# A change to a kernel

A Trainium2 kernel in raw Bass. Each change is traced through the code before it is run; then its result is given, and at the end why.

## The inputs

From the reference program:

~~~python
D_MODEL = 1024
BATCH = 1
SEQ = 1024
DEPTH = 2
N_MIXERS = 2
N_HEADS = 8
HEAD_DIM = 64
V_DIM = 2 * HEAD_DIM
Q_BLOCK = 128
ROPE_THETA = 10000.0
CONV_WIDTH = 3
D_FF = 2816
RMS_EPS = 1e-5
N_ATTN_LAYERS = (DEPTH + N_MIXERS - 1) // N_MIXERS
N_CONV_LAYERS = (DEPTH + N_MIXERS - 2) // N_MIXERS
kernel_name = 'hybrid_diffattn_shortconv_encoder'
_drawn_inputs = setup_inputs
def setup_inputs(seed: int = 0) -> dict:
    key = jax.random.key(seed)
    ks = jax.random.split(key, 24)
    def nrm(k, shape, scale):
        return jax.random.normal(k, shape, dtype=jnp.float32) * scale
    NA, NC, L = N_ATTN_LAYERS, N_CONV_LAYERS, DEPTH
    x = nrm(ks[0], (BATCH, SEQ, D_MODEL), 1.0)
    positions = jnp.broadcast_to(jnp.arange(SEQ, dtype=jnp.int32), (BATCH, SEQ))
    return {
        'x': x,
        'positions': positions,
        'attn_norm_g': 1.0 + nrm(ks[1], (NA, D_MODEL), 0.02),
        'attn_w_qkv': nrm(ks[2], (NA, D_MODEL, 3 * D_MODEL), D_MODEL ** -0.5),
        'attn_lambda_q1': nrm(ks[3], (NA, HEAD_DIM), 0.1),
        'attn_lambda_k1': nrm(ks[4], (NA, HEAD_DIM), 0.1),
        'attn_lambda_q2': nrm(ks[5], (NA, HEAD_DIM), 0.1),
        'attn_lambda_k2': nrm(ks[6], (NA, HEAD_DIM), 0.1),
        'attn_subln_g': 1.0 + nrm(ks[7], (NA, V_DIM), 0.02),
        'attn_w_o': nrm(ks[8], (NA, D_MODEL, D_MODEL), D_MODEL ** -0.5),
        'conv_norm_g': 1.0 + nrm(ks[9], (NC, D_MODEL), 0.02),
        'conv_w_in': nrm(ks[10], (NC, D_MODEL, 3 * D_MODEL), D_MODEL ** -0.5),
        'conv_w': nrm(ks[11], (NC, CONV_WIDTH, D_MODEL), CONV_WIDTH ** -0.5),
        'conv_w_out': nrm(ks[12], (NC, D_MODEL, D_MODEL), D_MODEL ** -0.5),
        'ffn_norm_g': 1.0 + nrm(ks[13], (L, D_MODEL), 0.02),
        'ffn_w_up': nrm(ks[14], (L, D_MODEL, 2 * D_FF), D_MODEL ** -0.5),
        'ffn_conv_w': nrm(ks[15], (L, CONV_WIDTH, 2 * D_FF), CONV_WIDTH ** -0.5),
        'ffn_conv_b': nrm(ks[16], (L, 2 * D_FF), 0.02),
        'ffn_w_down': nrm(ks[17], (L, D_FF, D_MODEL), D_FF ** -0.5),
        'final_norm_g': 1.0 + nrm(ks[18], (D_MODEL,), 0.02),
    }
def setup_inputs(seed=0):
    import zlib
    import numpy as np
    out = dict(_drawn_inputs(seed))
    spreads = {}
    factors = {'attn_lambda_q2': 35.789,
     'attn_subln_g': 2.86,
     'conv_norm_g': 2.721,
     'ffn_norm_g': 2.842,
     'ffn_conv_b': 2.929,
     'final_norm_g': 8.422}
    for name, (base, spread) in spreads.items():
        noise = np.random.default_rng([zlib.crc32(name.encode()), seed]).standard_normal(out[name].shape)
        drawn = base * np.exp(spread * noise) if base else spread * noise
        out[name] = __import__('jax').numpy.asarray(drawn.astype(out[name].dtype))
    for name, factor in factors.items():
        out[name] = (out[name] * factor).astype(out[name].dtype)
    return out
~~~

## The kernel

This version passes the check below. Parts that the changes do not touch are left out, as marked.

~~~python
from contextlib import ExitStack
import numpy as np
import concourse.bass as bass
from concourse import mybir
F32 = mybir.dt.float32
F32R = mybir.dt.float32r
I32 = mybir.dt.int32
ALU = mybir.AluOpType
ACT = mybir.ActivationFunctionType
AX_X = mybir.AxisListType.X
P = 128
D = 1024
S = 1024
KT = D // P
HALF = 512
DFF = 2816
FT = DFF // P
HEADS = 8
HD = 64
VD = 2 * HD
QT = S // P
# ... lines 22 to 44 left out
KP = KT // 2
# ... lines 46 to 52 left out
def wait(eng, sem, value):
    if isinstance(value, int) and value <= 0:
        return
    eng.wait_ge(sem, value)
def build(nc, x_in, positions, weights, ups, params_in, consts_in, lams_in, out):
    ctx = ExitStack()
    with ctx:
        def sb(name, shape, dt=F32, stack=ctx):
            return stack.enter_context(nc.sbuf_tensor(name, shape, dt))
        def sem(name):
            return ctx.enter_context(nc.semaphore(name))
        q_dram = [nc.dram_tensor(f"q{w}_scratch", (HEADS, P, S), F32, kind="Internal").ap() for w in ("h", "l")]
        k_dram = [nc.dram_tensor(f"k{w}_scratch", (HEADS, P, S), F32, kind="Internal").ap() for w in ("h", "l")]
        v_dram = [nc.dram_tensor(f"v{w}_scratch", (HEADS, P, S), F32, kind="Internal").ap() for w in ("h", "l")]
# ... lines 67 to 77 left out
        K = 1024
        XR = (nc.sbuf_base + 63) // 64 * 64
        AR = XR + 32 * K
        ER = AR + 168 * K
        def at(name, shape, where, dt=F32):
            return nc.alloc_sbuf_tensor_at(name, shape, dt, offset=where)
        X = at("X", [P, KT, S], XR)
        XGh = at("XGh", [P, KT, S], AR, F32R)
        XGl = at("XGl", [P, KT, S], AR + 32 * K, F32R)
        cu = at("cu", [P, S + 2], AR + 64 * K)
        R = at("R", [P, S], AR + 80 * K)
        Yh = at("Yh", [P, KT, S], AR + 84 * K, F32R)
        Yl = at("Yl", [P, KT, S], AR + 116 * K, F32R)
        Xr = at("Xr", [P, 4, S], XR + 16 * K, F32R)
        sq = at("sq", [P, 2, S], AR + 152 * K)
        acc = at("acc", [P, S], AR + 160 * K)
        Wst = [at(f"Wst{t}", [P, 2, 1024], ER + 8 * K * t, F32R) for t in range(2)]
        pos_land = at("pos_land", [P, S], AR + 72 * K, I32)
        W_more = at("W_more", [P, 2, 1024], AR + 40 * K, F32R)
        Wraw_more = at("Wraw_more", [P, 1024], AR + 44 * K)
        Wraw = [at(f"Wraw{t}", [P, 1024], ER + 8 * K * t + 4 * K) for t in range(2)]
        XB = [at(f"XB{t}", [P, 2, 7, HALF], AR + 28 * K * t, F32R) for t in range(KP)]
        XBf = [at(f"XBf{t}", [P, 2, 7, HALF], AR + 28 * K * t) for t in range(KP)]
        U1 = [at(f"U1_{t}", [P, 2, 4, HALF], AR + w * K, F32R) for t, w in enumerate((152, 112))]
        U1f = [at(f"U1f_{t}", [P, 2, 4, HALF], AR + w * K) for t, w in enumerate((152, 112))]
        U2 = [at(f"U2_{t}", [P, 2, 3, HALF], AR + w * K, F32R) for t, w in enumerate((140, 128))]
        U2f = [at(f"U2f_{t}", [P, 2, 3, HALF], AR + w * K) for t, w in enumerate((140, 128))]
        rawg = at("rawg", [P, S + 2], XR + 4 * K)
        rawv = at("rawv", [P, S + 2], XR + 4 * K + 4160)
        sP1, sP5, sU2 = (at(f"sP{t}", [P, HALF], XR + 4 * K + 8320 + 2 * K * t) for t in range(3))
        Tg = at("Tg", [P, S], XR + 10 * K + 8320)
        Tv = at("Tv", [P, S], XR + 14 * K + 8320)
        FR = at("FR", [P, S], XR + 28 * K)
        S4f = at("S4f", [P, HALF], ER + 16 * K)
        U2h_first = at("U2h_first", [P, 3, HALF], ER, F32R)
        U2l_first = at("U2l_first", [P, HALF], ER + 6 * K, F32R)
        h_rest = [0, 8, 16, 24, 92] + [36 + 8 * t for t in range(7)] + [92 + 8 * t for t in range(7)]
        h_at = [[144, 152, 160] + h_rest, [116, 124, 132] + h_rest]
        Hs = [[at(f"H{l}_{t}", [P, 2, S], AR + w * K, F32R) for t, w in enumerate(h_at[l])] for l in range(2)]
        Hf = [[at(f"Hf{l}_{t}", [P, S], AR + w * K + 4 * K) for t, w in enumerate(h_at[l])] for l in range(2)]
        y_at = [(140, 144), (148, 152), (156, 160), (164, 84), (88, 92), (96, 100), (104, 108), (128, 132)]
        y_last = (3, 4, 5, 6, 0, 1, 2, 7)
        Ys = [[at(f"Y{t}_{w}", [P, S], AR + where * K, F32R) for w, where in enumerate(y_at[t])] for t in range(KT)]
        Yf = [at(f"Yf{t}", [P, S], AR + y_at[t][1] * K) for t in range(KT)]
# ... lines 122 to 124 left out
        q_hl, k_hl, v_hl = ([Yh[:, t, :], Yl[:, t, :]] for t in range(3))
        P0 = [X[:, 0, :], X[:, 1, :]]
        P1_last = at("P1_last", [P, S], AR + 148 * K)
# ... lines 128 to 134 left out
        KK, QQ, VV = head_tiles(XGh, Xr, Yh, Yl)
        def is_first(h):
            return isinstance(h, int) and h == 0
        def is_last(h):
            return isinstance(h, int) and h == HEADS - 1
# ... lines 140 to 146 stand in the diff
        ot = osb
        dg = at("dg", [P, HALF], ER + 16 * K)[:, :]
# ... lines 149 to 155 stand in the diff
        def gcol(norm, kt):
            return par[:, C_NORM + norm * KT + kt:C_NORM + norm * KT + kt + 1]
        w_in = [sem("w_in0"), sem("w_in1")]
        w_hi, w_lo, tile_done = sem("w_hi"), sem("w_lo"), sem("tile_done")
        y_head = sem("y_head_read")
        x_in_sem = [sem(f"x_in{k}") for k in range(KT)]
        x_again = [sem(f"x_again{k}") for k in range(2)]
        x_st = [sem(f"x_stored{k}") for k in range(KT)]
        h_in = [sem(f"h_in{k}") for k in range(8)]
        par_in = sem("par_in")
        small_in, ones_set, pos_in = sem("small_in"), sem("ones_set"), sem("pos_in")
        lam_ch = sem("lam_ch")
        stored = sem("stored")
        N = [dict(x=sem(f"n{n}_x_final"), hi=sem(f"n{n}_hi"), lo=sem(f"n{n}_lo"), sq=sem(f"n{n}_sq"),
                  used=sem(f"n{n}_sq_used")) for n in range(5)]
        sum_done, sum_read, r_made, first_s3 = sem("norm_sum"), sem("norm_sum_read"), sem("norm_r"), sem("first_s3")
        G = [dict(cp=sem(f"g{l}_copied"), t=sem(f"g{l}_t_made")) for l in range(3)]
        final_out, last_half = sem("final_out"), sem("last_half")
        v_out, rot_read, rot_sum = sem("v_out"), sem("rot_read"), sem("rot_sum")
        vt_done, q_out, k_out = sem("vt_done"), sem("q_out"), sem("k_out")
        q_st, k_st, v_st = sem("q_stored"), sem("k_stored"), sem("v_stored")
        tab, sin_done = sem("rotary_tables"), sem("sin_done")
        lam_sum, lam_exp, lam_done = sem("lam_sum"), sem("lam_exp"), sem("lam_done")
        k_in, q_in, v_in = sem("k_landed"), sem("q_landed"), sem("v_landed")
        kh_made, kl_made, qh_made, ql_made = sem("kh_made"), sem("kl_made"), sem("qh_made"), sem("ql_made")
# ... lines 181 to 187 stand in the diff
        yh_made, yl_made = sem("yh_made"), sem("yl_made")
        cu_made, ct_mid, ct_made = sem("cu_made"), sem("ct_mid"), sem("ct_made")
        cy_made, cy_st, cyh, cyl = sem("cy_made"), [sem(f"cy_stored{t}") for t in range(2)], sem("cyh_made"), sem("cyl_made")
        y_in = [sem(f"y_in{t}") for t in range(KT - 2)]
        F = {k: sem(f"ffn_{k}") for k in ("a0", "a1", "b0", "b1", "sums", "hi", "lo", "mm", "out", "ev", "rn", "mid",
# ... lines 193 to 196 left out
        def load_tile(eng, n, s, cols=1024):
            wait(eng, tile_done, n - 1)
            eng.dma_start(Wraw[s][:, 0:cols], weights[bass.ds(n, 1), :, 0:cols].rearrange("a p n -> p (a n)")
                          ).then_inc(w_in[s], 16)
        def split_hi(act, n_half, s, cols=1024, more=False):
            act.wait_ge(w_in[s], 16 * (n_half + 1))
            w, raw = (W_more, Wraw_more) if more else (Wst[s], Wraw[s])
            act.activation(w[:, 0, 0:cols], raw[:, 0:cols], ACT.Copy).then_inc(w_hi, 1)
        def split_lo(pool, n, s, cols=1024, more=False):
            pool.wait_ge(w_hi, n + 1)
            w, raw = (W_more, Wraw_more) if more else (Wst[s], Wraw[s])
            pool.tensor_tensor(w[:, 1, 0:cols], raw[:, 0:cols], w[:, 0, 0:cols].bitcast(F32), ALU.subtract
# ... lines 209 to 215 left out
        def products(pe, ps, wh, wl, mh, ml, first, last):
            for w, m, begin in ((wh, mh, first), (wh, ml, False), (wl, mh, False)):
                for h in range(2):
                    ins = pe.matmul(ps[:, h * HALF:(h + 1) * HALF], w, m[:, h * HALF:(h + 1) * HALF],
                                    start=begin, stop=last and w is wl)
            return ins
        def full_job(pe, n, s, ps_slot, mh, ml, ready=None, head=False, more=False):
            pe.wait_ge(w_lo, n + 1)
            w = W_more if more else Wst[s]
            for kt in range(KT):
                if ready is not None:
                    pe.wait_ge(ready[0], kt + 1)
                    pe.wait_ge(ready[1], kt + 1)
                c = slice(kt * P, (kt + 1) * P)
                ins = products(pe, slot(ps_slot), w[:, 0, c], w[:, 1, c], mh[:, kt, :], ml[:, kt, :],
                               kt == 0, kt == KT - 1)
                if head and kt == KT - 3:
                    ins.then_inc(y_head, 1)
            ins.then_inc(tile_done, 1)
        def square_sum(pe, n):
            src = X[:, 0, :] if 0 < n < 4 else acc[:, :]
            pe.wait_ge(N[n]["used"], KT - 1)
            for h in range(2):
                ins = pe.matmul(slot(3)[:, h * HALF:(h + 1) * HALF], ones[:, :], src[:, h * HALF:(h + 1) * HALF],
                                start=True, stop=True)
            ins.then_inc(sum_done, 1)
# ... lines 242 to 246 left out
        def norm_hi(act, n, kt):
            x_ready(act, n, kt)
            act.activation(XGh[:, kt, :], X[:, kt, :], ACT.Copy, scale=gcol(n, kt)).then_inc(N[n]["hi"], 1)
        def norm_square(act, n, kt):
            x_ready(act, n, kt)
            wait(act, N[n]["used"], kt - 2)
# ... lines 253 to 258 left out
        def norm_lo(dve, n, kt):
            dve.wait_ge(N[n]["hi"], kt + 1)
            dve.scalar_tensor_tensor(out=XGl[:, kt, :], in0=X[:, kt, :], scalar=gcol(n, kt),
                                     in1=XGh[:, kt, :].bitcast(F32), op0=ALU.mult, op1=ALU.subtract
                                     ).then_inc(N[n]["lo"], 1)
        def norm_sum(eng, n, kt):
            eng.wait_ge(N[n]["sq"], kt + 1)
            wait(eng, N[n]["used"], kt - 1)
            eng.tensor_tensor(acc[:, :], acc[:, :], sq[:, kt % 2, :], ALU.add).then_inc(N[n]["used"], 1)
        def norm_factor(act, n):
# ... lines 269 to 271 left out
            act.activation(dst[:, :], slot(3), ACT.Ln, bias=epsb[:, 0:1], scale=1.0 / D).then_inc(sum_read, 1)
# ... lines 273 to 284 left out
        def run_steps(step, last):
# ... lines 286 to 288 left out
            for ii in range(QT, last + 1):
                step(HEADS - 1, ii, tail=True)
        def bank(p, role):
            b = (p % 2, 2 if p else 1, 3 if p else 4)[role]
            return PS[:, b * HALF:(b + 1) * HALF]
        def conv_ps(kind):
            return slot(2 + kind)
        def down_slot(j):
            return slot((1, 0, 2, 3)[j % 4])
# ... lines 298 to 302 left out
        def _(sp):
# ... lines 304 to 311 left out
            def whole(dram, h):
                return dram[bass.ds(h, 1)].rearrange("a p n -> p (a n)")
# ... lines 314 to 317 left out
            def load_k(h, parity):
                for c in range(2):
                    for w in range(2):
                        for half in range(2):
                            load_rows(KK[parity][w][c].bitcast(F32), half, k_dram[w], h, c, k_in)
            def load_q(h, qs):
                for c in range(2):
# ... lines 325 to 340 stand in the diff
                    sp.dma_start(whole(k_dram[w], h), k_hl[w].bitcast(F32)).then_inc(k_st, 16)
            def qkv_head(h, a):
                n = h * 3
                load_tile(sp, n + 2, a % 2)
# ... lines 345 to 378 left out
            store_k(HEADS - 2)
            for n in (T_WO, T_WO + 1):
                load_tile(sp, n, n % 2)
# ... lines 382 to 388 stand in the diff
                if not first:
                    sp.wait_ge(s_done, 16 * (h - 1))
                sp.wait_ge(k_in, 128 * h)
                sp.wait_ge(k_st, 32 * (h + 1))
                load_k(h, parity)
                sp.wait_ge(q_in, 64 * h)
                sp.wait_ge(q_st, 32 * (h + 1))
                load_q(h, parity)
# ... lines 397 to 403 stand in the diff
            for h in range(2, HEADS):
                load_head(h, h % 2)
            sp.wait_ge(s_done, 16 * (HEADS - 1))
            sp.wait_ge(pv_done, 2 * (HEADS - 1))
# ... lines 408 to 410 left out
            sp.wait_ge(pv_done, 2 * HEADS - 1)
# ... lines 412 to 527 left out
            for half in range(2):
                cols = slice(half * HALF, (half + 1) * HALF)
                for kt in range(KT):
                    sp.wait_ge(final_out, half * KT + kt + 1)
                    sp.dma_start(out[kt, :, cols], X[:, kt, cols]).then_inc(stored, 16)
            sp.wait_ge(stored, 16 * 2 * KT)
        @block.tensor
        def _(pe):
# ... lines 536 to 541 stand in the diff
            def qkv_pair(pair, first, heads=2):
                for a in range(heads):
                    h = pair * 2 + a
                    n = pair * 6 + a * 3
                    wait(pe, v_out, h)
                    full_job(pe, n, a, 0, XGh, XGl, (N[0]["hi"], N[0]["lo"]) if first and a == 0 else None)
                    wait(pe, rot_read, 2 * h - 1)
                    full_job(pe, n + 1, (a + 1) % 2, 1, XGh, XGl)
                    if first and a == 0:
                        square_sum(pe, 0)
                    wait(pe, rot_read, 2 * h)
                    full_job(pe, n + 2, a, 2, XGh, XGl)
                    if first and a == 0:
# ... lines 555 to 568 left out
            def scores(i, c):
                h, q, parity = i // QT, i % QT, i // QT % 2
# ... lines 571 to 573 left out
                wait(pe, e_done, 2 * i + c - 1)
                for half in range(2):
                    cols = slice(half * HALF, (half + 1) * HALF)
                    qs = QQ[q_set(h, parity)][c][:, q * P:(q + 1) * P]
                    pe.matmul(slot(c)[:, cols], qs, KK[parity][0][c][:, cols], start=True, stop=False)
                    ins = pe.matmul(slot(c)[:, cols], qs, KK[parity][1][c][:, cols], start=False, stop=True)
                ins.then_inc(s_done, 1)
# ... lines 581 to 586 stand in the diff
            def values(h, u, g, t, parity):
                if t == 0:
                    pe.wait_ge(al_made, 4 * u + 4)
                    wait(pe, o_copied, u)
# ... lines 591 to 602 stand in the diff
                pe.matmul(slot(3)[:, HALF:S], ones[:, :], osq, start=True, stop=True).then_inc(ss_done, 1)
            ahead = {0: (0, (0, 1)), 1: (0, (2, 3)), 5: (0, (4, 5, 6)), 6: (1, (0, 1, 2)), 7: (1, (3, 4, 5, 6))}
            def dense_ahead(a, kts):
                pe.wait_ge(w_lo, T_WO + a + 1)
                pe.wait_ge(e_done, 2 * HEADS * QT)
                for kt in kts:
                    pe.wait_ge(yh_made, 2 * kt + 2)
                    pe.wait_ge(yl_made, 2 * kt + 2)
                    c = slice(kt * P, (kt + 1) * P)
                    ins = products(pe, slot(a), Wst[a][:, 0, c], Wst[a][:, 1, c], Yh[:, kt, :], Yl[:, kt, :],
                                   kt == 0, kt == KT - 1)
                if kt == KT - 1:
                    ins.then_inc(tile_done, 1)
            def step(h, ii, tail=False):
                i = h * QT + ii
                if not tail:
                    scores(i, 1)
                if i == 0:
                    v_transpose(HEADS - 1)
# ... lines 622 to 627 stand in the diff
                    if lagged(h, q, tail):
                        values(h + q // QT, h * 2 + q // 4, q // 4 % 2, 2 * (lag - 6) + half, (h + q // QT) % 2)
                if lagged(h, ii - 2, tail):
                    transposes(i - 2, (ii - 2) % QT)
# ... lines 632 to 654 left out
            def up_weight(g, p, o, kp):
                s, c = u_set(g, p), slice(kp * P, (kp + 1) * P)
# ... lines 657 to 661 left out
            def up_product(g, p, o, kps):
                role = (0, 2, 0, 1, 0, 2, 0)[o]
                ps = bank(p, role)
                for kp in kps:
# ... lines 666 to 670 left out
                    ins = pe.matmul(ps, wl, bh, start=False, stop=kp == KP - 1, skip_group_check=True)
                return ins
            def up(g):
# ... lines 674 to 691 left out
                def half_pair(p):
# ... lines 693 to 695 left out
                    wait(pe, f["ev"], nth(g, "ev", 4 * p - 4))
# ... lines 697 to 717 left out
            def down(g, base):
                f = F
                def job(j, tiles, first, last):
# ... lines 721 to 723 left out
                    for t in tiles:
                        if m < 2:
                            pe.wait_ge(f["hl"], nth(g, "hl", t + 1))
                        k = slice((t - f0) * P, (t - f0 + 1) * P)
                        ins = products(pe, down_slot(j), Wst[s][:, 0, k], Wst[s][:, 1, k], Hs[g // 2][t][:, 0, :],
                                       Hs[g // 2][t][:, 1, :], t == f0, t == f1 - 1)
                        if g == 0 and j == len(CHUNKS) * KT - 1 and t == f0 + 2:
                            ins.then_inc(y_head, 1)
                    return ins
# ... lines 733 to 741 left out
                for j in range(2, len(CHUNKS) * KT):
                    pe.wait_ge(w_lo, base + j + 1)
                    if j < 20:
                        wait(pe, f["add"], nth(g, "add", j - 3))
# ... lines 746 to 751 left out
            def conv_out():
                def job(j, tiles, first, last):
                    s = (T_COUT + j) % 2
                    for t in tiles:
                        if j < 2:
                            pe.wait_ge(cyl, t + 1)
                        k = slice(t * P, (t + 1) * P)
                        ins = products(pe, down_slot(j), Wst[s][:, 0, k], Wst[s][:, 1, k], Ys[t][0][:, :], Ys[t][1][:, :],
                                       first and t == tiles[0], last and t == tiles[-1])
                        if j == KT - 1 and t == y_last[3]:
                            ins.then_inc(y_head, 1)
                    return ins
# ... lines 764 to 771 left out
                for j in range(2, KT):
                    pe.wait_ge(w_lo, T_COUT + j + 1)
                    wait(pe, N[3]["x"], j - 3)
                    job(j, y_last, True, True).then_inc(tile_done, 1)
            def square_half(half):
                cols = slice(half * HALF, (half + 1) * HALF)
                pe.wait_ge(N[4]["used"], KT - 1 + half)
                pe.matmul(slot(1)[:, cols], ones[:, :], acc[:, cols], start=True, stop=True).then_inc(sum_done, 1)
            def last_down(j, tiles):
                f0, s = tiles[0], (T_D1 + j) % 2
                for half in range(2):
                    cols = slice(half * HALF, (half + 1) * HALF)
                    for t in tiles:
                        k = slice((t - f0) * P, (t - f0 + 1) * P)
                        for w, m in ((0, 0), (0, 1), (1, 0)):
                            ins = pe.matmul(down_slot(j)[:, cols], Wst[s][:, w, k], Hs[1][t][:, m, cols],
# ... lines 788 to 790 left out
                    ins.then_inc((last_half, tile_done)[half], 1)
# ... lines 792 to 799 left out
        def _(act):
# ... lines 801 to 810 left out
                norm_square(act, 0, kt)
            def q_hi(h):
                act.wait_ge(q_out, h + 1)
                wait(act, q_st, h * 32)
# ... lines 815 to 822 stand in the diff
                act.activation(k_hl[0], k_res, ACT.Copy).then_inc(kh_made, 1)
            def qkv_pair(pair, first, heads=2):
                for a in range(heads):
                    h = pair * 2 + a
                    for j in range(3):
# ... lines 828 to 833 left out
                        if first and c == 0:
                            norm_factor(act, 0)
                        if first and c == 1:
# ... lines 837 to 854 left out
            def step(h, ii, tail=False):
                i = h * QT + ii
                if not tail:
                    act.wait_ge(nb_done, 2 * i + 1)
                    wait(act, a_done, i - 1)
                    act.activation(P0[ii % 2], slot(0), ACT.Exp, bias=nb[:, 2 * (ii % 2):2 * (ii % 2) + 1],
                                   scale=-1.0, accum_out=rsum[:, 0, ii:ii + 1]).then_inc(e_done, 1)
                if lagged(h, ii - 2, tail):
                    q = (ii - 2) % QT
# ... lines 864 to 871 stand in the diff
                    act.activation(P1[i % 3], slot(1), ACT.Exp, bias=nb[:, 2 * (ii % 2) + 1:2 * (ii % 2) + 2],
                                   scale=-1.0, accum_out=rsum[:, 1, ii:ii + 1]).then_inc(e_done, 1)
                if i == 0:
                    v_hi(HEADS - 1)
                    w_hi_static(T_WO + 1)
                if on(h, ii - 11, tail):
                    u = h * 2 + (ii - 11) // 4
                    act.wait_ge(ss_done, u + 1)
                    act.activation(z, slot(3)[:, HALF:S], ACT.Ln, scale=EPS).then_inc(ln_done, 1)
                    act.wait_ge(ln_done, u + 1)
                    act.activation(z, z, ACT.Exp, scale=-0.5).then_inc(z_done, 1)
                if on(h, ii - 9, tail):
                    u = h * 2 + (ii - 9) // 4
                    act.wait_ge(pv_done, u + 1)
                    wait(act, o_scaled, u)
                    act.activation(osq, slot(3)[:, 0:HALF], ACT.Square, scale=(VD * EPS) ** -0.5).then_inc(o_sq, 1)
                    wait(act, yl_made, u)
                    act.activation(osb, slot(3)[:, 0:HALF], ACT.Copy, scale=lam[:, 5:6]).then_inc(o_copied, 1)
                if on(h, ii - 12, tail):
                    u = h * 2 + (ii - 12) // 4
                    act.wait_ge(o_scaled, u + 1)
                    act.activation(Yh[:, u // 2, u % 2 * HALF:(u % 2 + 1) * HALF], ot, ACT.Copy
# ... lines 894 to 896 left out
            def copied(g, p, role, mm, dst, ev):
                act.wait_ge(F["mm"], nth(g, "mm", 7 * p + mm))
                wait(act, F["ev"], nth(g, "ev", 4 * (p - 1) + ev))
                act.activation(dst[:, :], bank(p, role), ACT.Copy).then_inc(F["out"], 1)
            def spread(g, kt, between=None):
# ... lines 902 to 908 left out
                act.activation(dst, X[:, kt, :].rearrange("p (a n) -> p a n", a=2), ACT.Copy, scale=gcol(n, kt)
                               ).then_inc(G[g]["cp"], 1)
                if between is not None:
                    w_hi_static(between)
                if kt % 2 == 0:
                    act.wait_ge(G[g]["t"], 5 * i + 2)
                    act.activation(XB[i][:, 0, 0:2, :], XBf[i][:, 1, 0:2, :], ACT.Copy).then_inc(N[n]["hi"], 1)
                else:
                    act.wait_ge(G[g]["t"], 5 * i + (3 if kt == KT - 1 else 5))
                    if kt < KT - 1:
                        act.activation(XB[i][:, 0, 2:7, :], XBf[i][:, 1, 2:7, :], ACT.Copy).then_inc(N[n]["hi"], 1)
                    else:
                        act.activation(XB[i][:, 0, 2:4, :], XBf[i][:, 1, 2:4, :], ACT.Copy).then_inc(N[n]["hi"], 1)
# ... lines 922 to 925 left out
                        act.activation(XB[i][:, 0, 4:7, :], XBf[i][:, 1, 4:7, :], ACT.Copy).then_inc(N[n]["hi"], 1)
# ... lines 927 to 929 left out
            def up_hi(g, p, part):
                f, s = F, u_set(g, p)
                if part == 0:
                    act.wait_ge(f["sums"], nth(g, "sums", 4 * p + 2))
                    act.activation(U1[s][:, 0, :, :], U1f[s][:, 1, :, :], ACT.Copy).then_inc(f["hi"], 1)
                else:
                    act.wait_ge(f["sums"], nth(g, "sums", 4 * p + 4))
                    act.activation(U2[s][:, 0, :, :], U2f[s][:, 1, :, :], ACT.Copy).then_inc(f["hi"], 1)
            def first_hi(g):
# ... lines 939 to 941 left out
                act.activation(U2h_first[:, 0, :], U2f[s][:, 1, 1, :], ACT.Copy)
                act.activation(U2h_first[:, 1, :], S4f[:, :], ACT.Copy)
                act.activation(U2h_first[:, 2, :], U2f[s][:, 1, 2, :], ACT.Copy).then_inc(f["hi"], 1)
# ... lines 945 to 957 left out
            def ffn(g, base):
                f, n, l = F, g + 1, g // 2
                def middle(p, kind):
                    act.wait_ge(f["rn"], nth(g, "rn", 2 * p + kind + 1))
                    wait(act, f["h"], nth(g, "h", p))
# ... lines 963 to 968 left out
                def h_hi(t):
                    act.wait_ge(h_in[t % 8], 16 * (l * len(range(t % 8, FT, 8)) + t // 8 + 1))
                    act.activation(Hs[l][t][:, 0, :], Hf[l][t][:, :], ACT.Copy).then_inc(f["hh"], 1)
# ... lines 972 to 1011 left out
            def conv():
                f, g = F, CONV
                def middle(p):
                    act.wait_ge(cu_made, p // 3 * 2 + p % 3 + 1)
                    wait(act, cy_made, p // 3 * 2)
                    act.activation(conv_ps(p % 3), rawg[:, 1:S + 1], ACT.Copy, scale=conv_col(p // 3 * 2 + p % 3, 1)
                                   ).then_inc(ct_mid, 1)
                def y_hi(t):
# ... lines 1020 to 1025 left out
                    act.activation(Ys[t][0][:, :], src[:, :], ACT.Copy).then_inc(cyh, 1)
# ... lines 1027 to 1056 left out
            def last_square(half):
                cols = slice(half * HALF, (half + 1) * HALF)
                act.wait_ge(N[4]["x"], KT + half)
                act.wait_ge(N[4]["used"], KT - 3)
                act.activation(sq[:, 1, cols], X[:, KT - 1, cols], ACT.Square).then_inc(N[4]["sq"], 1)
            def last_factor(half):
                cols = slice(half * HALF, (half + 1) * HALF)
                act.wait_ge(sum_done, 5 + half)
                act.activation(R[:, cols], slot(1)[:, cols], ACT.Ln, bias=epsb[:, 0:1], scale=1.0 / D
                               ).then_inc(sum_read, 1)
                act.wait_ge(sum_read, 5 + half)
                act.activation(R[:, cols], R[:, cols], ACT.Exp, scale=-0.5).then_inc(r_made, 1)
# ... lines 1069 to 1073 left out
        def _(dve):
# ... lines 1075 to 1081 left out
            def value_out(h, done):
                dve.wait_ge(tile_done, done)
                wait(dve, vt_done, h)
                dve.tensor_tensor(v_res, slot(0), R[:, :], ALU.mult).then_inc(v_out, 1)
            def tabled(count, ins):
                ins.then_inc(tab, 1)
# ... lines 1088 to 1114 left out
            dve.scalar_tensor_tensor(out=lam[:, 4:5], in0=lam[:, 3:4], scalar=-LAMBDA_INIT, in1=lam[:, 2:3],
                                     op0=ALU.add, op1=ALU.subtract).then_inc(lam_done, 1)
# ... lines 1117 to 1119 left out
            def rotate(n_done, n_rot, ps_slot, res, out_sem, before, count):
                dve.wait_ge(tile_done, n_done)
                wait(dve, before, count)
                dve.tensor_tensor(rot_a, slot(ps_slot), cos_r, ALU.mult).then_inc(rot_sum, 1)
                for q in range(4):
                    o, i = slice(32 * q, 32 * q + 32), slice(32 * (q ^ 1), 32 * (q ^ 1) + 32)
                    ins = dve.tensor_tensor(rot_b[o], slot(ps_slot)[i], sin_r[o], ALU.mult)
                ins.then_inc(rot_read, 1)
                dve.wait_ge(rot_sum, n_rot)
                dve.wait_ge(rot_read, n_rot)
                dve.tensor_tensor(res, rot_a, rot_b, ALU.add).then_inc(out_sem, 1)
            def q_lo(h):
                dve.wait_ge(qh_made, h + 1)
# ... lines 1133 to 1140 stand in the diff
            def qkv_head(h):
                if not is_first(h):
                    value_out(h, 3 * h + 1)
                rotate(3 * h + 2, 2 * h + 1, 1, q_res, q_out, kl_made, h)
# ... lines 1145 to 1157 left out
            def minimum(i, ii, c):
                b = 2 * (ii % 2) + c
                dve.wait_ge(s_done, 2 * i + c + 1)
                dve.tensor_reduce(nb[:, b:b + 1], slot(c), axis=AX_X, op=ALU.min).then_inc(nb_done, 1)
            def step(h, ii, tail=False):
# ... lines 1163 to 1165 left out
                if lagged(h, ii - 1, tail):
                    dve.wait_ge(e_done, 2 * i)
                    wait(dve, co_done, 2 * i - 2)
# ... lines 1169 to 1175 left out
                    dve.wait_ge(co_done, 2 * i)
                    dve.scalar_tensor_tensor(out=P1[(i - 1) % 3], in0=P1[(i - 1) % 3], scalar=coef[:, 3:4],
                                             in1=P0[q % 2], op0=ALU.mult, op1=ALU.add).then_inc(a_done, 1)
# ... lines 1179 to 1186 stand in the diff
                dve.tensor_tensor(X[:, kt, :], ps, X[:, kt, :], ALU.add).then_inc(N[norm]["x"], 1)
                if norm < 4 and kt:
                    norm_lo(dve, norm, kt - 1)
                elif norm == 4 and kt > 1:
                    norm_sum(dve, norm, kt - 1)
            def operands(g, kt):
# ... lines 1193 to 1195 left out
                def lo(a, b, count):
                    dve.wait_ge(N[n]["hi"], count)
                    dve.tensor_tensor(XB[i][:, 1, a:b, :], XBf[i][:, 1, a:b, :], XB[i][:, 0, a:b, :].bitcast(F32),
                                      ALU.subtract).then_inc(N[n]["lo"], 1)
                dve.wait_ge(G[g]["cp"], kt + 1)
                if kt % 2 == 0:
                    for j in (O_T2, O_T1):
                        dve.tensor_tensor(o(j), o(O_T3), o(O_B11), ALU.subtract).then_inc(made, 1)
# ... lines 1204 to 1206 left out
                else:
                    dve.wait_ge(made, 5 * i + 2)
                    dve.tensor_tensor(o(O_T2), o(O_B22), o(O_T2), ALU.subtract).then_inc(made, 1)
                    dve.tensor_tensor(o(O_T3), o(O_B22), o(O_T3), ALU.subtract).then_inc(made, 1)
                    dve.wait_ge(made, 5 * i + 3)
                    dve.tensor_tensor(o(O_T4), o(O_B21), o(O_T2), ALU.subtract).then_inc(made, 1)
# ... lines 1213 to 1218 left out
            def x_add(g, kt):
# ... lines 1220 to 1222 left out
                ps = down_slot(kt) if g else slot(kt % 2)
# ... lines 1224 to 1229 left out
            lower, upper = slice(1, HALF + 1), slice(HALF + 1, S + 1)
            def pads(g):
                dve.wait_ge(N[g + 1]["used"], KT - 4)
                for t in (rawg, rawv):
                    dve.memset(t[:, 0:1], 0.0)
                    ins = dve.memset(t[:, S + 1:S + 2], 0.0)
                ins.then_inc(F["pad"], 1)
# ... lines 1237 to 1249 left out
            def c21(g, p):
# ... lines 1251 to 1253 left out
                dve.tensor_tensor(rawv[:, lower], bank(p, 0), FR[:, 0:HALF], ALU.mult).then_inc(F["ev"], 1)
            def normed(g, p):
                dve.wait_ge(F["ev"], nth(g, "ev", 4 * p + 3))
                dve.tensor_tensor(rawg[:, 1:S + 1], rawg[:, 1:S + 1], FR[:, :], ALU.mult).then_inc(F["rn"], 1)
                dve.tensor_tensor(rawv[:, upper], rawv[:, upper], FR[:, HALF:S], ALU.mult).then_inc(F["rn"], 1)
            dve.wait_ge(x_again[0], 16)
            dve.wait_ge(x_again[1], 16)
            def ffn(g, base):
# ... lines 1262 to 1279 left out
                def h_lo(t):
                    dve.wait_ge(f["hh"], nth(g, "hh", t + 1))
                    dve.tensor_tensor(Hs[l][t][:, 1, :], Hf[l][t][:, :], Hs[l][t][:, 0, :].bitcast(F32), ALU.subtract
# ... lines 1283 to 1317 left out
            def conv():
# ... lines 1319 to 1334 left out
                def outputs(p):
# ... lines 1336 to 1338 left out
                    for t, (dst, raw) in enumerate(((Tv, rawg), (Tg, rawv))):
                        dve.wait_ge(F["rn"], nth(g, "rn", 2 * p + t + 1))
                        wait(dve, cy_st[t], 16 * k)
# ... lines 1342 to 1369 left out
            def last_add(half):
                cols = slice(half * HALF, (half + 1) * HALF)
# ... lines 1372 to 1374 left out
            def last_sum(half):
                cols = slice(half * HALF, (half + 1) * HALF)
                dve.wait_ge(N[4]["sq"], KT + half)
                dve.wait_ge(N[4]["used"], KT - 2)
                dve.tensor_tensor(acc[:, cols], acc[:, cols], sq[:, 1, cols], ALU.add).then_inc(N[4]["used"], 1)
            def final(half, kt):
                cols = slice(half * HALF, (half + 1) * HALF)
# ... lines 1382 to 1396 left out
        def _(pool):
# ... lines 1398 to 1403 left out
            def step(h, ii, tail=False):
                i = h * QT + ii
                if lagged(h, ii - 1, tail):
# ... lines 1407 to 1410 left out
                    wait(pool, a_done, i - 1)
                    pool.tensor_tensor(coef[:, 3:4], coef[:, 1:2], rsum[:, 0, q:q + 1], ALU.mult).then_inc(co_done, 1)
                    wait(pool, dg_done, (i - 1) // 4 - 1)
                    pool.tensor_tensor(s0sq[:, q:q + 1], rsum[:, 0, q:q + 1], rsum[:, 0, q:q + 1], ALU.mult
                                       ).then_inc(s0sq_done, 1)
                if ii < QT:
                    wait(pool, a_done, i)
                if on(h, ii - 7, tail):
# ... lines 1419 to 1421 left out
                    wait(pool, sqd_done, u)
# ... lines 1423 to 1430 left out
                if on(h, ii - 13, tail):
                    u = h * 2 + (ii - 13) // 4
                    cols = slice(u % 2 * HALF, (u % 2 + 1) * HALF)
# ... lines 1434 to 1482 left out
            def square_add(g, kt):
                n = g + 1
                pool.wait_ge(N[n]["sq"], kt + 1)
                wait(pool, N[n]["used"], kt - 1)
# ... lines 1487 to 1549 left out
def kernel(x, positions, attn_norm_g, attn_w_qkv, attn_lambda_q1, attn_lambda_k1, attn_lambda_q2, attn_lambda_k2,
# ... lines 1551 to 1574 left out
    ins = {
# ... lines 1576 to 1587 left out
~~~

## The check

Each version is built for the chip and then run in the instruction-level simulator with its race detector on. The run must end, and the outputs must be finite and agree with the reference within bounds. A version can fail by a data race, a semaphore race, a deadlock, NaN or inf, wrong values, a read of memory that it has not written, or a refusal by the build. The simulator fills memory that was never written with NaN and refuses most reads of bytes that still belong to an earlier tile.

## Change 1, to the kernel above

~~~diff
--- before.py
+++ after.py
@@ -140,7 +140,11 @@
         def q_set(h, parity):
             return 2 if h == 0 else parity
         At = at("At", [P, 68, HALF], AR + 32 * K, F32R)
+        At_whole = at("At_whole", [P, 68, HALF], AR + 32 * K)
+        v_whole = at("v_whole", [P, S], AR + (84 + 8) * K)
         A_HI, A_LO = (0, 8), (16, 60)
+        SPLIT_T = KT - 2
+        split_cols, whole_cols = slice(0, SPLIT_T * P), slice(SPLIT_T * P, S)
         on_q = at("on_q", [P, 2, HALF], AR + 80 * K)
         osq, osb = on_q[:, 0, :], on_q[:, 1, :]
         z = osq
@@ -149,7 +153,12 @@
         ident4 = ident.rearrange("p (a n) -> p a n", a=1).to_broadcast([P, 4, P])
         def a_tile(where, q):
             b = where[q // 4]
-            return At[:, b:b + 8, q % 4 * P:(q % 4 + 1) * P]
+            return At[:, b:b + SPLIT_T, q % 4 * P:(q % 4 + 1) * P]
+        def a_whole_tile(q):
+            b = A_HI[q // 4]
+            return At_whole[:, b + SPLIT_T:b + KT, q % 4 * P:(q % 4 + 1) * P]
+        def by_tiles(cols):
+            return slot(2)[:, cols].rearrange("p (t n) -> p t n", n=P)
         lams = cu[:, 0:4 * HD]
         def slot(s):
             return PS[:, s * 1024:(s + 1) * 1024]
@@ -181,7 +190,7 @@
         vh_made, vl_made = sem("vh_made"), sem("vl_made")
         s_done, nb_done, e_done = sem("s_done"), sem("nb_done"), sem("e_done")
         inv_done, co_done, a_done, t_done = sem("inverse_done"), sem("coef_done"), sem("a_done"), sem("t_done")
-        ah_made, al_made = sem("ah_made"), sem("al_made")
+        ah_made, al_made, a_whole = sem("ah_made"), sem("al_made"), sem("a_whole_made")
         s0sq_done, dg_done, sqd_done = sem("s0sq_done"), sem("dg_done"), sem("squares_and_eps")
         pv_done, o_copied, o_sq, ss_done = sem("pv_done"), sem("o_copied"), sem("o_squared"), sem("ss_done")
         ln_done, z_done, o_scaled = sem("ln_done"), sem("z_done"), sem("o_scaled")
@@ -325,16 +334,20 @@
                     for w in range(2):
                         load_rows(QQ[qs][c].bitcast(F32), w, q_dram[w], h, c, q_in)
             def load_v(h, parity):
-                for w in range(2):
-                    sp.dma_start(VV[parity][w].bitcast(F32), whole(v_dram[w], h)).then_inc(v_in, 16)
+                sp.dma_start(VV[parity][0].bitcast(F32), whole(v_dram[0], h)).then_inc(v_in, 16)
+                sp.dma_start(VV[parity][1][:, split_cols].bitcast(F32), whole(v_dram[1], h)[:, split_cols]
+                             ).then_inc(v_in, 16)
             def store_q(h):
                 sp.wait_ge(ql_made, h + 1)
                 for w in range(2):
                     sp.dma_start(whole(q_dram[w], h), q_hl[w].bitcast(F32)).then_inc(q_st, 16)
             def store_v(h):
                 sp.wait_ge(vl_made, h + 1)
-                for w in range(2):
-                    sp.dma_start(whole(v_dram[w], h), v_hl[w].bitcast(F32)).then_inc(v_st, 16)
+                sp.wait_ge(vh_made, 2 * h + 2)
+                sp.dma_start(whole(v_dram[0], h)[:, split_cols], v_hl[0][:, split_cols].bitcast(F32)).then_inc(v_st, 16)
+                sp.dma_start(whole(v_dram[0], h)[:, whole_cols], v_whole[:, whole_cols]).then_inc(v_st, 16)
+                sp.dma_start(whole(v_dram[1], h)[:, split_cols], v_hl[1][:, split_cols].bitcast(F32)
+                             ).then_inc(v_st, 16)
             def store_k(h):
                 sp.wait_ge(kl_made, h + 1)
                 for w in range(2):
@@ -382,7 +395,7 @@
             store_q(HEADS - 1)
             store_k(HEADS - 1)
             sp.wait_ge(vt_done, HEADS)
-            sp.wait_ge(v_st, 32)
+            sp.wait_ge(v_st, 48)
             load_v(0, 0)
             store_v(HEADS - 1)
             def load_head(h, parity, first=False):
@@ -397,7 +410,7 @@
                 if not first:
                     sp.wait_ge(pv_done, 2 * (h - 1))
                 sp.wait_ge(v_in, 32 * h)
-                sp.wait_ge(v_st, 32 * (h + 1))
+                sp.wait_ge(v_st, 48 * (h + 1))
                 load_v(h, parity)
             sp.wait_ge(tile_done, T_WO)
             load_head(1, 1, True)
@@ -536,6 +549,7 @@
             def v_transpose(h):
                 pe.wait_ge(v_out, h + 1)
                 wait(pe, vl_made, h)
+                wait(pe, vh_made, 2 * h)
                 for t in range(KT):
                     ins = pe.transpose(slot(3)[:, t * P:(t + 1) * P], v_res[:, t * P:(t + 1) * P], ident)
                 ins.then_inc(vt_done, 1)
@@ -581,6 +595,7 @@
             def transposes(i, q):
                 pe.wait_ge(a_done, i + 1)
                 wait(pe, al_made, i)
+                wait(pe, a_whole, i)
                 for t in range(KT):
                     ins = pe.transpose(slot(2)[:, t * P:(t + 1) * P], P1[i % 3][:, t * P:(t + 1) * P], ident)
                 ins.then_inc(t_done, 1)
@@ -591,12 +606,16 @@
                     if g == 0:
                         pe.wait_ge(v_in, 32 * (h + 1))
                 c = slice(t * P, (t + 1) * P)
-                for w, m in ((0, A_HI), (0, A_LO), (1, A_HI)):
-                    first, last = t == 0 and w == 0 and m is A_HI, t == KT - 1 and w == 1
-                    ins = pe.matmul(slot(3)[:, 0:HALF], VV[parity][w][:, c], At[:, m[g] + t, :],
-                                    start=first, stop=last)
-                if t == KT - 1:
-                    ins.then_inc(pv_done, 1)
+                if t < SPLIT_T:
+                    for w, m in ((0, A_HI), (0, A_LO), (1, A_HI)):
+                        pe.matmul(slot(3)[:, 0:HALF], VV[parity][w][:, c], At[:, m[g] + t, :],
+                                  start=t == 0 and w == 0 and m is A_HI, stop=False)
+                else:
+                    pe.wait_ge(a_whole, 4 * u + 4)
+                    ins = pe.matmul(slot(3)[:, 0:HALF], VV[parity][0][:, c].bitcast(F32),
+                                    At_whole[:, A_HI[g] + t, :], start=False, stop=t == KT - 1)
+                    if t == KT - 1:
+                        ins.then_inc(pv_done, 1)
             def subln_sum(u):
                 pe.wait_ge(sqd_done, u + 1)
                 wait(pe, ln_done, u)
@@ -622,6 +641,7 @@
                 if i == 2:
                     pe.wait_ge(rot_read, 2 * HEADS)
                     pe.wait_ge(vl_made, HEADS)
+                    pe.wait_ge(vh_made, 2 * HEADS)
                 def values_of(half):
                     lag = 6 + (ii - 6) % 4
                     q = ii - lag
@@ -815,8 +835,10 @@
                 act.activation(q_hl[0], q_res, ACT.Copy, scale=-SCALE).then_inc(qh_made, 1)
             def v_hi(h):
                 act.wait_ge(vt_done, h + 1)
-                wait(act, v_st, h * 32)
-                act.activation(v_hl[0], slot(3), ACT.Copy).then_inc(vh_made, 1)
+                wait(act, v_st, h * 48)
+                act.activation(v_hl[0][:, split_cols], slot(3)[:, split_cols], ACT.Copy).then_inc(vh_made, 1)
+                act.activation(v_whole[:, whole_cols], slot(3)[:, whole_cols], ACT.Copy
+                               ).then_inc(vh_made, 1)
             def k_hi(h):
                 act.wait_ge(k_out, h + 1)
                 wait(act, k_st, h * 32)
@@ -864,8 +886,8 @@
                     act.wait_ge(t_done, i - 1)
                     if q % 4 == 0:
                         wait(act, pv_done, h * 2 + (ii - 2) // 4 - 1)
-                    act.activation(a_tile(A_HI, q), slot(2).rearrange("p (t n) -> p t n", n=P), ACT.Copy
-                                   ).then_inc(ah_made, 1)
+                    act.activation(a_tile(A_HI, q), by_tiles(split_cols), ACT.Copy).then_inc(ah_made, 1)
+                    act.activation(a_whole_tile(q), by_tiles(whole_cols), ACT.Copy).then_inc(a_whole, 1)
                 if not tail:
                     act.wait_ge(nb_done, 2 * i + 2)
                     wait(act, t_done, i - 2)
@@ -1133,8 +1155,9 @@
                 dve.scalar_tensor_tensor(out=q_hl[1], in0=q_res, scalar=-SCALE, in1=q_hl[0].bitcast(F32),
                                          op0=ALU.mult, op1=ALU.subtract).then_inc(ql_made, 1)
             def v_lo(h):
-                dve.wait_ge(vh_made, h + 1)
-                dve.tensor_tensor(v_hl[1], slot(3), v_hl[0].bitcast(F32), ALU.subtract).then_inc(vl_made, 1)
+                dve.wait_ge(vh_made, 2 * h + 2)
+                dve.tensor_tensor(v_hl[1][:, split_cols], slot(3)[:, split_cols], v_hl[0][:, split_cols].bitcast(F32),
+                                  ALU.subtract).then_inc(vl_made, 1)
             def k_lo(h):
                 dve.wait_ge(kh_made, h + 1)
                 dve.tensor_tensor(k_hl[1], k_res, k_hl[0].bitcast(F32), ALU.subtract).then_inc(kl_made, 1)
@@ -1179,8 +1202,9 @@
                 if lagged(h, ii - 2, tail):
                     q = (ii - 2) % QT
                     dve.wait_ge(ah_made, i - 1)
-                    dve.tensor_tensor(a_tile(A_LO, q), slot(2).rearrange("p (t n) -> p t n", n=P),
-                                      a_tile(A_HI, q).bitcast(F32), ALU.subtract).then_inc(al_made, 1)
+                    dve.wait_ge(a_whole, i - 1)
+                    dve.tensor_tensor(a_tile(A_LO, q), by_tiles(split_cols), a_tile(A_HI, q).bitcast(F32),
+                                      ALU.subtract).then_inc(al_made, 1)
             run_steps(step, 9)
             def add_and_norm(kt, ps, jobs, norm):
                 dve.wait_ge(tile_done, jobs)
~~~

### Trace

1. Hunks in order.
 - Hunk 1: adds `At_whole` (F32, same bytes as `At`), `v_whole` at AR + 92 K, `SPLIT_T = 6`, `split_cols` 0:768 and `whole_cols` 768:1024.
 - Hunk 2: `a_tile` shrinks to 6 rows. `a_whole_tile` names the other 2 rows, and `by_tiles` views part of slot(2).
 - Hunk 3: new semaphore `a_whole`.
 - Hunk 4: `load_v` loads the high part whole and the low part for 768 columns. `store_v` issues three DMAs and also waits on `vh_made`.
 - Hunks 5 and 6: `v_st` thresholds go from 32 to 48 per head.
 - Hunk 7: `v_transpose` also waits on `vh_made`.
 - Hunk 8: `transposes` also waits on `a_whole`.
 - Hunk 9: `values` uses three products for t < 6 and one F32 product for t = 6, 7.
 - Hunk 10: the PE wait at i == 2 gains `vh_made`.
 - Hunk 11: `v_hi` becomes two activations, each incrementing `vh_made`.
 - Hunk 12: the Act copy of the transposed A becomes two, on `ah_made` and `a_whole`.
 - Hunk 13: `v_lo` covers 768 columns.
 - Hunk 14: the A low part waits on both semaphores and covers 6 tiles.

2. Addresses. `Yh` is at AR + 84 K with 4 KiB per row, so `Yh[:, 2, :]`, which is `v_hl[0]`, starts at AR + 92 K. `v_whole` at `AR + (84 + 8) * K` is exactly those bytes. `At` has 68 × 2 KiB = 136 KiB, from AR + 32 K to AR + 168 K, which is the end of the A region (ER). `At_whole` is identical in extent. The `at` helper already makes overlapping views, such as `Hs` and `Hf`, so no new bytes are claimed.

3. Shapes. `by_tiles(split_cols)` is 768 columns as [P, 6, 128], and `a_tile` gives rows b to b+5 by 128 columns: equal. `by_tiles(whole_cols)` is [P, 2, 128], and `a_whole_tile` gives rows b+6 and b+7: equal. For q = 5, b = 8, so the whole rows are 14 and 15, short of row 16 where `A_LO` begins. The ops read PSUM and write 4-byte SBUF data on Act and DVE. All are legal.

4. Does every v column reach its reader? For head h, Act writes columns 0:768 rounded through `v_hl[0]` and 768:1024 plain through `v_whole`. The stores send 0:768 and 768:1024 to `v_dram[0]` and 0:768 to `v_dram[1]`. `load_v` reads all of `v_dram[0]` and only 0:768 of `v_dram[1]`. The unwritten 768:1024 of `v_dram[1]` is never read. `VV[parity][1]` is used only under `if t < SPLIT_T`, at most columns 640:768. No NaN source here.

5. `v_st` counts. Three stores of 16 make 48. `v_hi(h)` waits `h * 48`: for h = 0 nothing is needed, for h = 3 it is 144, which is heads 0 to 2 complete, and for h = 7 it is 336. Could increments of a later head fill an earlier threshold? Store h+1 needs `vl_made` h+2, which needs `v_hi(h+1)`, which needs all 48(h+1). Heads are therefore serial and the thresholds are exact. `load_v(0, 0)` waits 48, all of head 0. `load_head(7)` waits 384, the full total. `v_in` still gets two DMAs per head, agreeing with the printed waits of `32 * h` and `32 * (h + 1)`. Since one head's loads precede the next through `v_in >= 32 * h`, those counts stay unambiguous too.

6. Could an omitted wait still use 32 per head of `v_st`? `Yh[:, 2, :]` is overwritten by head 2's attention output while head 7's store may read it. No printed wait on `v_st` orders this, and `head_tiles` is not among the printed lines. The verdict cannot rest on it.

7. `vh_made` now reaches 2h+2 after head h. `v_lo(h)` waits `2 * h + 2`, so DVE reads slot(3) only after both Act reads are complete. The split range crosses banks 6 and 7, while the second Act read is in bank 7. The PSUM page of the Trainium skill makes two engines on one bank and quadrant an error even for two reads, and the wait prevents that. `v_transpose(h)` waits `vl_made >= h` and `vh_made >= 2 * h`, so PE does not overwrite slot(3) early. At i == 2 PE wants 16, and head 7's `v_hi` at Act's i == 0 supplies it. That `v_hi` needs `v_transpose(7)` at PE's i == 0, earlier on PE. No cycle from this.

8. `store_v(h)` waits both `vl_made >= h + 1` and `vh_made >= 2h + 2`, so the plain columns have landed before the DMA reads them. For h < 7 the next write of those bytes is `v_hi(h+1)`, held by the 48(h+1) count, which includes the third store. Both are closed.

9. A path, first trip i = 2, q = 0. PE transposes tile 0 with waits skipped at zero. Act waits `t_done >= 1`, copies six tiles (`ah_made` = 1) and then two (`a_whole` = 1). DVE waits for both at i - 1 = 1 and then reads slot(2). Act and DVE never overlap on banks 4 and 5. Next, `transposes(1, 1)` waits `al_made >= 1` and `a_whole >= 1`, so neither reader is still on the banks. Middle, i = 20: tile 18, both counts 19, and PE waits 19 before tile 19. Last tile 63: count 64. Act runs once per `lagged` trip with both increments in the same branch, so the counts match in the tail.

10. Reuse of A buffers. At q % 4 == 0 Act waits `pv_done >= h * 2 + (ii - 2) // 4 - 1`. For group k that is k - 1, meaning group k - 2 in the same buffer is finished. Both copies follow that wait on the Act queue. `pv_done` is attached to the t = 7 F32 matmul, and the skill's TensorE page has matmuls complete in program order, so earlier reads are covered. Rows b+6 and b+7 are written before `a_whole >= 4u + 4` passes: u = 0 needs 4, u = 15 needs 64, both produced. `al_made >= 4u + 4` at t == 0 already implies it, since DVE's low step waits on `a_whole`. This wait cannot hang PE anew.

11. Is the mixed accumulation legal? At t = 0 the first product has `start=True` and the others False. t = 7 has `stop=True`. All write slot(3)[:, 0:HALF], one 2 KiB bank, so bits set at t = 0 make t = 6 and 7 accumulate. Stationary `VV[...][:, c].bitcast(F32)` is [128, 128] F32 and moving `At_whole[:, A_HI[g] + t, :]` is [128, 512] F32: both sides have the same type. F32 operands already run elsewhere, in `square_sum` with `acc`. The Trainium skill does not say that one group may not mix F32R and F32 matmuls, and accumulation is by PSUM bits on fp32 output.

12. Values. For t < 6, the hi·hi, hi·lo and lo·hi terms remain. For t = 6 and 7 a full F32 product of unrounded operands replaces them, with no low term omitted. V's whole columns come from slot(3) unrounded, and A's from slot(2) unrounded. Reading those bytes through F32R would round them, but no matmul does so: F32R `At` is read only at rows m[g]+t with t < 6. The result is at least as precise.

13. Other neighbours. `osq` and `osb` readers of slot(3) wait on `pv_done`, which stays at the group's last matmul. One more semaphore is added. Register-valued h works in `h * 48` and `2 * h`, like `h * 32` and `2 * h` before.

14. Weighing. The riskiest new access is the F32 read of `At_whole` rows b+6 and b+7 and their later overwrite. It is closed by `pe.wait_ge(a_whole, 4 * u + 4)` and the `pv_done` wait ahead of both Act copies. The residual doubts are an unseen `v_st` threshold and the builder's treatment of the mixed group. The forecast is that the version should pass.

Verdict before the run: it passes the check (chance of passing: 82 in 100).

### Result

The version passed the check.

## Why change 1 passed

A near version read memory that it had not written, or went out of bounds:

~~~text
RuntimeError: Attempt to read data for sbuf tensor Yh_54 (id: 20) accessed memory that's potentially conflicting with
  - v_whole_208 (line 83, 
~~~

From that version to this one:

~~~diff
--- before.py
+++ after.py
@@ -345,5 +345,6 @@
                 sp.wait_ge(vl_made, h + 1)
                 sp.wait_ge(vh_made, 2 * h + 2)
-                sp.dma_start(whole(v_dram[0], h), v_hl[0].bitcast(F32)).then_inc(v_st, 16)
+                sp.dma_start(whole(v_dram[0], h)[:, split_cols], v_hl[0][:, split_cols].bitcast(F32)).then_inc(v_st, 16)
+                sp.dma_start(whole(v_dram[0], h)[:, whole_cols], v_whole[:, whole_cols]).then_inc(v_st, 16)
                 sp.dma_start(whole(v_dram[1], h)[:, split_cols], v_hl[1][:, split_cols].bitcast(F32)
                              ).then_inc(v_st, 16)
@@ -395,5 +396,5 @@
             store_k(HEADS - 1)
             sp.wait_ge(vt_done, HEADS)
-            sp.wait_ge(v_st, 32)
+            sp.wait_ge(v_st, 48)
             load_v(0, 0)
             store_v(HEADS - 1)
@@ -410,5 +411,5 @@
                     sp.wait_ge(pv_done, 2 * (h - 1))
                 sp.wait_ge(v_in, 32 * h)
-                sp.wait_ge(v_st, 32 * (h + 1))
+                sp.wait_ge(v_st, 48 * (h + 1))
                 load_v(h, parity)
             sp.wait_ge(tile_done, T_WO)
@@ -835,5 +836,5 @@
             def v_hi(h):
                 act.wait_ge(vt_done, h + 1)
-                wait(act, v_st, h * 32)
+                wait(act, v_st, h * 48)
                 act.activation(v_hl[0][:, split_cols], slot(3)[:, split_cols], ACT.Copy).then_inc(vh_made, 1)
                 act.activation(v_whole[:, whole_cols], slot(3)[:, whole_cols], ACT.Copy
~~~

The easiest place to break is the store of v. `v_hi` writes columns 0:768 through `v_hl[0]`, a view of `Yh`, and columns 768:1024 through `v_whole`, a second tensor on the same bytes at AR + 92 K.

The near version stored all 1024 columns with `v_hl[0].bitcast(F32)`. Its last 256 columns were therefore read as `Yh` after `v_whole` had written them. The message names exactly these two tensors: a read of `Yh_54` conflicting with `v_whole_208`. The printed part does not give the reading instruction, but this DMA is the only read of `Yh` that the repair changes, and the repaired version passed. The deciding rule is the check's, shown by the message: most reads of bytes must go through the tensor that wrote them last.

In the passing version `v_hl[0][:, split_cols]` and `v_whole[:, whole_cols]` are stored separately, so each DMA reads under its writer's name. The third DMA raises a head's total to 48. The waits `wait(act, v_st, h * 48)`, `sp.wait_ge(v_st, 48)` and `sp.wait_ge(v_st, 48 * (h + 1))` follow it.

The A tiles obey the same rule: `At` is read only for t < 6 and `At_whole` only for t = 6 and 7. Both versions address the same v bytes in the store, so the near version's fault looks like one of naming only; a chip was not run.

The trace in hindsight. The forecast was right. Step 4 decided it by following each v column from writer to store, and step 5 confirmed 48, 144, 336 and 384. Step 4 closed on coverage and unwritten DRAM columns, however, and never stated that a read of 768:1024 through `Yh` would be refused. Step 12 noted the matching split for `At`, but only as a matter of rounding. Step 14 ranked `At_whole` riskiest, while the near version failed on `v_whole`. Step 6's question of an omitted wait rested on left-out lines. The pass settles, for the simulator and build, the order of head 7's store before head 2's attention output and the mixed F32R and F32 accumulation group; neither is settled for a chip.

To carry over. When a change writes part of a buffer through a second tensor placed over the same bytes, check that every later read, DMA stores included, takes each column range through the tensor that last wrote it. When that splits a DMA in two, recount every threshold on its semaphore.
